# A change to a kernel

A Trainium2 kernel in Tile for eight cores. Each change is traced through the code before it is run; then its result is given, and at the end why.

## The inputs

From the reference program:

~~~python
D_MODEL = 1024
BATCH = 1
SEQ = 1024
DEPTH = 1
N_META = 16
CONF_DIM = D_MODEL
CONF_KERNEL = 31
SSM_EXPAND = 2
D_INNER = SSM_EXPAND * D_MODEL
SSM_HEADDIM = 64
SSM_HEADS = D_INNER // SSM_HEADDIM
SSM_GROUPS = 4
HEADS_PER_GROUP = SSM_HEADS // SSM_GROUPS
D_STATE = 128
SSM_CONV = 7
CHUNK = 128
META_PAD = CHUNK - N_META
XBC_DIM = D_INNER + 2 * SSM_GROUPS * D_STATE
D_FF = -(-8 * D_MODEL // (3 * 256)) * 256
IN_SPLITS = (CONF_DIM, CONF_DIM, D_INNER, D_INNER, SSM_GROUPS * D_STATE, SSM_GROUPS * D_STATE,
             SSM_HEADS, SSM_HEADS, D_MODEL, D_MODEL)
IN_DIM = sum(IN_SPLITS)
EPS = 1e-6
kernel_name = "gated_conformer_bissd_hybrid_block"
_first_inputs = setup_float32
_narrow_inputs = setup_float32
~~~

The reference program's inputs, by name, type and shape, before any split over the cores:

~~~text
x: bfloat16 [1, 1024, 1024]
meta_tokens: bfloat16 [16, 1024]
norm_mix: bfloat16 [1, 1024]
w_in: bfloat16 [1, 1024, 9280]
conv_dw_w: bfloat16 [1, 31, 1024]
conv_dw_b: bfloat16 [1, 1024]
conv_ln_g: bfloat16 [1, 1024]
conv_ln_b: bfloat16 [1, 1024]
conv_out_w: bfloat16 [1, 1024, 1024]
ssm_conv_w: bfloat16 [1, 7, 3072]
ssm_conv_b: bfloat16 [1, 3072]
dt_bias_f: bfloat16 [1, 32]
dt_bias_b: bfloat16 [1, 32]
a_log_f: bfloat16 [1, 32]
a_log_b: bfloat16 [1, 32]
ssm_d: bfloat16 [1, 32]
ssm_norm_w: bfloat16 [1, 2048]
ssm_out_w: bfloat16 [1, 2048, 1024]
w_o: bfloat16 [1, 1024, 1024]
norm_ffn: bfloat16 [1, 1024]
w_gate: bfloat16 [1, 1024, 2816]
w_up: bfloat16 [1, 1024, 2816]
w_down: bfloat16 [1, 2816, 1024]
norm_final: bfloat16 [1024]
~~~

## The kernel

This version passes the check below. Lines that stand in the diff are not repeated here, as marked.

~~~python
import numpy as np
import ml_dtypes
from concourse import mybir
import concourse.bass as bass
from concourse.kernels.custom_comms import mesh
AF = mybir.ActivationFunctionType
OP = mybir.AluOpType
BF = mybir.dt.bfloat16
F32 = mybir.dt.float32
ALL = ("core_a", "core_b", "hbm")
G8 = [list(range(8))]
T = 1040
NEG = -1.0e30
def input_shard_spec():
    return {
        "conv_dw_w": (None, None, ALL),
        "conv_dw_b": (None, ALL),
        "dt_bias_f": (None, ALL),
        "dt_bias_b": (None, ALL),
        "a_log_f": (None, ALL),
        "a_log_b": (None, ALL),
        "ssm_d": (None, ALL),
        "ssm_norm_w": (None, ALL),
    }
def _consts():
    p = np.arange(128)[:, None]
    q = np.arange(128)[None, :]
    tri = np.concatenate([(p <= q), (p >= q), (p > q), (p < q), np.ones((128, 128)), (p == q)], axis=1).astype(np.float32)
    ident = (p == q).astype(np.float32)
# ... lines 30 to 43 stand in the diff
    V, S, P, PE = nc.vector, nc.scalar, nc.gpsimd, nc.tensor
    tri_np, bfc_np = _consts()
    tri_d = nc.inline_tensor(tri_np, name="c_tri")
    bfc_d = nc.inline_tensor(bfc_np, name="c_bf")
    pid = nc.sync.partition_id()
    grp = pid // 2
    from contextlib import ExitStack
    with ExitStack() as es:
        W = es.enter_context(tc.sbuf_pool(name="W", bufs=1))
        X = es.enter_context(tc.sbuf_pool(name="X", bufs=1))
        PS = es.enter_context(tc.psum_pool(name="PS", bufs=8))
        class Reg:
            def __init__(self, pool, start, end):
                self.pool, self.p, self.end, self.start = pool, start, end, start
            def __call__(self, name, shape, dt=BF):
                n = int(np.prod(shape[1:])) * mybir.dt.size(dt)
                n = (n + 31) // 32 * 32
                at = self.p
                self.p += n
                assert self.p <= self.end, (name, self.p, self.end)
                return self.pool.tile(list(shape), dt, name=name, tag=name, offset=at)
        def ps(dt=F32):
# ... lines 66 to 75 stand in the diff
        wt = {}
        for key, w in [("dt", 8), ("gg", 128), ("gv", 128), ("xs", 256), ("B", 128), ("C", 128), ("z", 256), ("gc", 128), ("gs", 128)]:
            wt[key] = R0("w_" + key, [128, 8, w])
        mine = R0("mine", [128, 8, 128])
# ... lines 80 to 87 stand in the diff
        apad = R1("apad", [128, T + 16])
        cv = R1("cv", [128, 4, T])
# ... lines 90 to 99 stand in the diff
        half = R2("half", [128, 8], F32)
        dcol_bf = R2("dcol", [128, 2])
        dtb_bf = R2("dtb", [128, 16])
        D = [R2(f"D{i}", [128, 9, 8], F32) for i in range(8)]
        dec = R2("dec", [128, 9, 8], F32)
        wst = R2("wst", [128, 9, 8], F32)
        Q2 = R2("Q2", [128, 9, 8], F32)
        tri = R2("tri", [128, 768], F32)
        xown = R2("xown", [128, 1024])
        th0 = R2.p
        th = R2("th", [128, 1024])
        vt0 = R2.p
        vT = R2("vT", [128, 8, 264])
        vt1 = R2.p
        vR = R2("vR", [128, 8, 264])
        aR = R2("aR", [128, 8, 128])
        gR = R2("gR", [128, 8, 2, 128])
        mc = R2("mc", [128, 8, 128])
        lns = R2("lns", [128, 4, 128], F32)
        gt0 = R2.p
        VL = R2("VL", [128, 8, 2, 32])
# ... lines 121 to 137 stand in the diff
        nc.scalar.dma_start(out=vrow0[0:8, :], in_=ins["norm_mix"][0].rearrange("(r c) -> r c", c=128))
        nc.scalar.dma_start(out=bfc[:], in_=bfc_d[:, :])
        nc.sync.dma_start(out=xm[0:16], in_=ins["meta_tokens"][:, :])
        def wl(key, o, w, off):
            nc.sync.dma_start(out=wt[key][:, :, o:o + w], in_=win[:, :, bass.ds(off, w)])
        wl("gg", 0, 128, pid * 128 + 1024)
# ... lines 144 to 157 stand in the diff
            ss, rr, r2 = st[:, i:i + 1], st[:, 2 + i:3 + i], st[:, 4 + i:5 + i]
            S.activation(th[:n], t[:n], AF.Square, accum_out=ss[:n])
            V.tensor_scalar(rr[:n], ss[:n], 1.0 / 1024, 1e-6, OP.mult, OP.add)
            P.tensor_tensor(r2[:n], rr[:n], half[:n, 0:1], OP.pow)
            V.tensor_scalar(xsc[:n], t[:n], r2[:n], None, OP.mult)
            pp = ps(BF)
            for k in range(8):
                PE.transpose(pp[:, k * 128:k * 128 + n], xsc[:n, k * 128:(k + 1) * 128], ident[:n, :n])
            V.tensor_tensor(dst, pp[:].rearrange("p (k t) -> p k t", k=8)[:, :, :n],
                            vec0[:].unsqueeze(2).to_broadcast([128, 8, n]), OP.mult)
        pt = ps(BF)
        PE.transpose(pt[:, 0:8], vrow0[0:8, :], ident[0:8, 0:8])
        V.tensor_copy(vec0[:], pt[:, 0:8])
# ... lines 171 to 176 stand in the diff
        def vload(keys, src, n):
            nonlocal rows
            nc.scalar.dma_start(out=vrow[rows:rows + n, :], in_=src)
            for k_, r_ in keys:
                RW[k_] = rows + r_
            rows += n
        sreg = nc.scalar.partition_id()
# ... lines 184 to 194 stand in the diff
        vload([("dwb", 0)], ins["conv_dw_b"][:, :], 1)
        vload([("nf", 0)], ins["norm_ffn"][0].rearrange("(r c) -> r c", c=128), 8)
        vload([("lg", 0)], ins["conv_ln_g"][0].rearrange("(r c) -> r c", c=128), 8)
        vload([("lb", 0)], ins["conv_ln_b"][0].rearrange("(r c) -> r c", c=128), 8)
        vload([("nw", 0)], ins["ssm_norm_w"][0].rearrange("(r c) -> r c", c=128), 2)
        assert rows <= 128
        for i, k in enumerate(["dt_bias_f", "dt_bias_b", "a_log_f", "a_log_b"]):
            nc.scalar.dma_start(out=dtb_bf[:, 4 * i:4 * i + 4], in_=ins[k][0:1, :].to_broadcast([128, 4]))
        nc.scalar.dma_start(out=tri[:], in_=tri_d[:, :])
        sd = ins["ssm_d"][:, :]
        for h in range(4):
            nc.scalar.dma_start(out=dcol_bf[64 * (h % 2):64 * (h % 2) + 64, h // 2:h // 2 + 1],
                                in_=sd[0:1, h:h + 1].to_broadcast([64, 1]))
        pt = ps(BF)
        PE.transpose(pt[:, 0:128], vrow[:], ident)
# ... lines 210 to 220 stand in the diff
        dr, ab, dtt, lnd, adt, cumv, sufv, tmp = [z_[:] for z_ in D]
        P.memset(dr, -60.0)
        P.memset(vT[:, :, 256:264], 0.0)
        P.memset(VL[:], 0.0)
        P.memset(VR[:], 0.0)
        P.memset(VL[:, :, :, 12:24], 1.0)
        P.memset(VR[:, :, :, 0:12], 1.0)
        nega = smalls[:, 32:40]
        S.activation(nega, dtb_bf[:, 8:16], AF.Exp)
        V.tensor_scalar(nega, nega, -1.0, None, OP.mult)
        SEG = [(16, 512), (528, 512)]
        def proj(w, meta):
            outp = []
            for (s, n) in SEG + ([(0, 16)] if meta else []):
                b = ps()
                for k in range(8):
                    r_ = hn[:, (s - 16) // 128:(s - 16) // 128 + 4, k, :] if n == 512 else hm[:, k, :]
                    o_ = b[:].rearrange("p (r t) -> p r t", r=4) if n == 512 else b[:, :16]
                    mm(o_, w[:, k, :], r_, k == 0, k == 7)
                outp.append((b, s, n))
            return outp
        dps = ps()
        for c in range(9):
            n = 128 if c < 8 else 16
            for k in range(8):
                mm(dps[:n, c * 8:c * 8 + 8], hn[:, c, k, :] if c < 8 else hm[:, k, :], wt["dt"][:, k, :], k == 0, k == 7)
        V.tensor_tensor(D[0][:, 0:8, :], dps[:, 0:64].rearrange("p (c e) -> p c e", c=8),
                        dtb_bf[:, 0:8].unsqueeze(1).to_broadcast([128, 8, 8]), OP.add)
        V.tensor_tensor(D[0][:16, 8, :], dps[:16, 64:72], dtb_bf[:16, 0:8], OP.add)
        V.scalar_tensor_tensor(ab, dr, -1.0, dr, OP.mult, OP.min)
        for (bg, s, n), (bv, _, _) in zip(proj(wt["gg"], True), proj(wt["gv"], True)):
# ... lines 252 to 257 stand in the diff
        V.tensor_scalar(tmp, dtt, 1e-18, None, OP.max)
        S.activation(lnd, tmp, AF.Ln)
        V.tensor_tensor(adt, dtt, nega.unsqueeze(1).to_broadcast([128, 9, 8]), OP.mult)
        for i, w in enumerate([wt["xs"][:, :, 0:128], wt["xs"][:, :, 128:256], wt["B"], wt["C"]]):
            for q, (b, s, n) in enumerate(proj(w, True)):
                if q == 0:
# ... lines 264 to 269 stand in the diff
        a4 = adt.rearrange("p c (d h) -> p c d h", d=2)
        mm(cview[:, :, 0], tri[:, 0:128], a4[:, :, 0], True, True)
        mm(cview[:, :, 1], tri[:, 128:256], a4[:, :, 1], True, True)
        mm(sview[:, :, 0], tri[:, 256:384], a4[:, :, 0], True, True)
        mm(sview[:, :, 1], tri[:, 384:512], a4[:, :, 1], True, True)
        mm(cps[:, 144:216], tri[:, 512:640], adt.rearrange("p c e -> p (c e)"), True, True)
        V.tensor_copy(cumv, cps[:, 0:72].rearrange("p (c e) -> p c e", c=9))
        V.tensor_tensor(sufv, cps[:, 72:144].rearrange("p (c e) -> p c e", c=9), lnd, OP.add)
# ... lines 278 to 289 stand in the diff
            for i in range(3):
                o = dst[:, :, :, off + 4 * i:off + 4 * i + 4]
                sv = src[:, 0:8, :].rearrange("p c (d h) -> p c d h", d=2)
                V.tensor_copy(o, sv)
                if i < 2:
# ... lines 295 to 331 stand in the diff
            b = ps()
            for k in range(8):
                mm(b[:].rearrange("p (r t) -> p r t", r=4), wt["z"][:, k, 128 * j:128 * j + 128], hn[:, 4 * q:4 * q + 4, k, :], k == 0, k == 7)
            S.activation(sz[:, j, s - 16:s - 16 + 512], b[:], AF.Silu)
        def g_unit(gi, q):
            b = ps()
# ... lines 338 to 358 stand in the diff
        rtmp = [RD(f"rtmp{i}", [128, 256]) for i in range(2)]
        V.tensor_tensor(sq[:], aR[:], aR[:], OP.mult)
        b = ps()
        for k in range(8):
            mm(b[:, 0:1], aR[:, k], ones[:, 0:1], k == 0, k == 7)
        for k in range(8):
            mm(b[:, 1:2], sq[:, k], ones[:, 0:1], k == 0, k == 7)
        sc = lns[:, 0, 0:16]
        V.tensor_scalar(sc[:, 0:2], b[:, 0:2], 1.0 / 1024, None, OP.mult)
        V.tensor_tensor(sc[:, 2:3], sc[:, 0:1], sc[:, 0:1], OP.mult)
        V.scalar_tensor_tensor(sc[:, 3:4], sc[:, 1:2], 1e-6, sc[:, 2:3], OP.add, OP.subtract)
        P.tensor_tensor(sc[:, 4:5], sc[:, 3:4], half[:, 0:1], OP.pow)
        identf = tri[:, 640:768]
        V.tensor_scalar(lns[:, 1], identf, sc[:, 0:1], None, OP.mult)
        V.tensor_scalar(lns[:, 2], identf, sc[:, 4:5], None, OP.mult)
        b = ps()
        mm(b[:, 0:256], tri[:, 512:640], lns[:, 1:3].rearrange("p a t -> p (a t)"), True, True)
        V.tensor_tensor(ln[:], aR[:], b[:, 0:128].unsqueeze(1).to_broadcast([128, 8, 128]), OP.subtract)
# ... lines 377 to 382 stand in the diff
            return Pst[:, c + 1, 256:512]
        def rec(E, src, c, d0):
            tmp_ = rtmp[d0]
            E.tensor_tensor(tmp_[:].rearrange("p (h q) -> p h q", h=4), src.rearrange("p (h q) -> p h q", h=4),
                            dec[:, c, 4 * d0:4 * d0 + 4].unsqueeze(2).to_broadcast([128, 4, 64]), OP.mult)
            o = Pst[:, c, 256 * d0:256 * d0 + 256]
            E.tensor_tensor(o, tmp_[:], o, OP.add)
        for c in range(7):
            rec(V, SF(c), c, 0)
        for c in range(6, 0, -1):
            rec(P, SB_(c), c, 1)
        ypb = None
        ssb = ps()
        for c in range(8):
            j0 = 16 + c * 128
            ef, eb, m_, m2, cf, cb = sm[c % 2]
            g = ps()
            mm(g[:, 0:128], cv[:, 2, j0:j0 + 128], cv[:, 3, j0:j0 + 128], True, True)
            gs_ = gsm[c % 2]
            S.activation(gs_[:], g[:, 0:128], AF.Copy)
# ... lines 403 to 420 stand in the diff
            for pr in range(2):
                for step in range(3):
                    for hh in range(2):
                        h = 2 * pr + hh
                        o = ypb[pr][64 * hh:64 * hh + 64, (c % 4) * 128:(c % 4) * 128 + 128]
                        last = 2 if c < 7 else 1
                        if step == 0:
                            mm(o, xbt[:, c, 64 * h:64 * h + 64], m2[:, h], True, False)
                        elif step == 1:
                            mm(o, SF(c)[:, 64 * h:64 * h + 64], cf[:, h], False, last == 1)
                        elif c < 7:
                            mm(o, SB_(c)[:, 64 * h:64 * h + 64], cb[:, h], False, True)
            if c % 4 == 3:
                q0 = (c // 4) * 512
                s0 = 4 * (c // 4)
                for pr in range(2):
                    V.scalar_tensor_tensor(vtmp[pr][:], cv[:, pr, 16 + q0:16 + q0 + 512], dcol_bf[:, pr:pr + 1], ypb[pr][:], OP.mult, OP.add)
                    V.tensor_tensor(vtmp[pr][:], vtmp[pr][:], sz[:, pr, q0:q0 + 512], OP.mult)
                    S.activation(vsq[:, pr], vtmp[pr][:], AF.Square)
                    V.tensor_scalar(vT[:, s0:s0 + 4, 128 * pr:128 * pr + 128], vtmp[pr][:].rearrange("p (s t) -> p s t", s=4), vc("nw", pr), None, OP.mult)
                for s in range(4):
                    for pr in range(2):
                        mm(ssb[:, s0 + s:s0 + s + 1], vsq[:, pr, 128 * s:128 * s + 128], ones[:, 0:1], pr == 0, pr == 1)
                V.tensor_copy(vT[:, s0:s0 + 4, 256], ssb[:, s0:s0 + 4])
                V.tensor_tensor(vT[:, s0:s0 + 4, 257], ssb[:, s0:s0 + 4], vT[:, s0:s0 + 4, 256], OP.subtract)
        mesh.tile_mesh_alltoall_device(tc, vR[:], vT[:], replica_groups=G8)
        for hf in range(2):
            b = ps()
# ... lines 449 to 458 stand in the diff
        RV = Reg(X, vt0, vt1)
# ... lines 460 to 477 stand in the diff
        V.tensor_tensor(rsd[:], ident.unsqueeze(1).to_broadcast([128, 4, 128]), sg4[:, 8:12].unsqueeze(2).to_broadcast([128, 4, 128]), OP.mult)
        rb = ps()
        mm(rb[:], ones, rsd[:].rearrange("p g t -> p (g t)"), True, True)
        S.activation(rsb[:], rb[:].rearrange("p (g t) -> p g t", g=4), AF.Copy)
        for g in range(4):
            V.tensor_tensor(vN[:, 2 * g:2 * g + 2], vR[:, 2 * g:2 * g + 2, 0:256].rearrange("p r (a t) -> p r a t", a=2),
                            rsb[:, g].unsqueeze(1).unsqueeze(1).to_broadcast([128, 2, 2, 128]), OP.mult)
        for hf in range(2):
            b = ps()
# ... lines 487 to 493 stand in the diff
        nc.sync.dma_start(out=wd[:], in_=ins["w_down"][0].rearrange("(k p) n -> p k n", p=128))
        for hf in range(2):
            b = ps()
            for k in range(8):
                mm(b[:], mT[:, k], wo[:, k, 512 * hf:512 * hf + 512], k == 0, k == 7)
            V.scalar_tensor_tensor(h2[:, 512 * hf:512 * hf + 512], b[:], 0.5, xown[:, 512 * hf:512 * hf + 512], OP.mult, OP.add)
            S.activation(hb[:, 512 * hf:512 * hf + 512], h2[:, 512 * hf:512 * hf + 512], AF.Copy)
            pp = ps(BF)
            for k in range(4):
                PE.transpose(pp[:, k * 128:(k + 1) * 128], hb[:, 512 * hf + k * 128:512 * hf + (k + 1) * 128], ident)
            V.tensor_tensor(hT[:, 4 * hf:4 * hf + 4], pp[:, 0:512].rearrange("p (k t) -> p k t", k=4),
                            vec[:, RW["nf"] + 4 * hf:RW["nf"] + 4 * hf + 4].unsqueeze(2).to_broadcast([128, 4, 128]), OP.mult)
        S.activation(hj[:], h2[:], AF.Square, accum_out=s2[:, 0:1])
        V.tensor_scalar(s2[:, 1:2], s2[:, 0:1], 1.0 / 1024, 1e-6, OP.mult, OP.add)
        P.tensor_tensor(s2[:, 2:3], s2[:, 1:2], half[:, 0:1], OP.pow)
        h1 = W.tile([128, 2816], BF, name="h1", tag="h1", offset=49152)
        h1T = W.tile([128, 22, 128], BF, name="h1T", tag="h1T", offset=49152 + 5632)
        def ffn_t(nb):
            o = nb * 512
            n = 512 if nb < 5 else 256
            pp = ps(BF)
# ... lines 515 to 530 stand in the diff
        h3 = W.tile([128, 1024], F32, name="h3", tag="h3", offset=49152 + 11264)
        dn = [ps(), ps()]
        for k in range(22):
            for hf in range(2):
                mm(dn[hf][:], h1T[:, k], wd[:, k, 512 * hf:512 * hf + 512], k == 0, k == 21)
        for hf in range(2):
            V.tensor_tensor(h3[:, 512 * hf:512 * hf + 512], dn[hf][:], h2[:, 512 * hf:512 * hf + 512], OP.add)
        S.activation(hj[:], h3[:], AF.Square, accum_out=s2[:, 3:4])
        V.tensor_scalar(s2[:, 4:5], s2[:, 3:4], 1.0 / 1024, 1e-6, OP.mult, OP.add)
        P.tensor_tensor(s2[:, 5:6], s2[:, 4:5], half[:, 0:1], OP.pow)
        V.scalar_tensor_tensor(fin[:], h3[:], s2[:, 5:6], nfb[:], OP.mult, OP.mult)
        allo = X.tile([128, 8, 1024], BF, name="allo", tag="allo", offset=0)
        mesh.tile_mesh_allgather_device(tc, allo[:], fin[:], "R p f -> S p R f", replica_groups=G8)
        nc.sync.dma_start(out=outs[0][0].rearrange("(r p) f -> p r f", p=128), in_=allo[:])
~~~

## The check

Each version is built for the chip and then run in the instruction-level simulator with its race detector on. The run must end, and the outputs must be finite and agree with the reference within bounds. A version can fail by a data race, a semaphore race, a deadlock, NaN or inf, wrong values, a read of memory that it has not written, or a refusal by the build. The simulator fills memory that was never written with NaN and refuses most reads of bytes that still belong to an earlier tile. Tile gives a tile its slot at its first write; tiles of one tag take their slots in the order in which the code first writes them, while other ready work may be reordered; a deadlock over slots is found when the kernel is built.

## Change 1, to the kernel above

~~~diff
--- before.py
+++ after.py
@@ -30,14 +30,12 @@
     maskf = np.where(p <= q, 0.0, NEG)
     maskb = np.where(p >= q, 0.0, NEG)
     r = np.arange(128)
-    onesA = np.zeros((128, 4, 128), np.float32)
-    for i in range(4):
-        onesA[32 * i + 12:32 * i + 24, i, :] = 1.0
-    blk = np.zeros((128, 4), np.float32)
-    blk[r, r // 32] = 1.0
+    onesE = np.zeros((128, 128), np.float32)
+    onesE[r % 32 >= 24, :] = 1.0
     ind = np.zeros((128, 4), np.float32)
     ind[r, r % 4] = 1.0
-    bfc = np.concatenate([ident, maskf, maskb, np.ones((128, 128)), onesA.reshape(128, 512), blk, ind], axis=1)
+    m32 = (p % 32 == np.arange(32)[None, :]).astype(np.float32)
+    bfc = np.concatenate([ident, maskf, maskb, np.ones((128, 128)), onesE, ind, m32], axis=1)
     return tri, bfc.astype(ml_dtypes.bfloat16)
 def kernel(tc, ins, outs):
     nc = tc.nc
@@ -66,10 +64,13 @@
             return PS.tile([128, 512 if dt == F32 else 1024], dt, name="b", tag="b")
         def mm(out, lhsT, rhs, start, stop):
             return PE.matmul(out, lhsT, rhs, start=start, stop=stop)
-        wcs = W.tile([128, 24, 1024], BF, name="wcs", tag="wcs", offset=0)
-        RW_ = Reg(W, 49152, 65536)
-        sm = [[RW_(f"sm{i}_{k}", [128, 4, 128]) for k in range(6)] for i in range(2)]
-        xw = [RW_(f"xw{i}", [128, 2, 4, 64]) for i in range(2)]
+        wc = W.tile([128, 8, 1024], BF, name="wc", tag="wc", offset=0)
+        RS = Reg(W, 16384, 49152)
+        Ss = [RS(f"Ss{i}", [128, 4, T + 8]) for i in range(3)]
+        Sa = W.tile([128, 4, T + 16], BF, name="Sa", tag="Sa", offset=49152)
+        DR = es.enter_context(tc.tile_pool(name="DR", bufs=1, space=bass.MemoryType.DRAM))
+        da = DR.tile([128, T + 16], BF, name="da", tag="da")
+        dx = [DR.tile([128, T + 6], BF, name=f"dx{i}", tag=f"dx{i}") for i in range(4)]
         R0 = Reg(X, 0, 45056)
         hn = R0("hn", [128, 8, 8, 128])
         hm = R0("hm", [128, 8, 16])
@@ -80,8 +81,10 @@
         xm = R0("xm", [128, 1024])
         xsc = R0("xsc", [128, 1024])
         R1 = Reg(X, 45056, 90112)
-        dgc = R1("dgc", [128, 31, 128])
-        dgs = R1("dgs", [128, 28, 128])
+        stat = R1("stat", [128, 64, 32])
+        rd0 = R1.p
+        Ss.append(R1("Ss3", [128, 4, T + 8]))
+        rd1 = R1.p
         raw0 = R1.p
         raw = R1("raw", [128, 4, T + 6])
         raw1 = R1.p
@@ -90,10 +93,13 @@
         sz = R1("sz", [128, 2, 1024])
         xbt = R1("xbt", [128, 9, 384])
         R2 = Reg(X, 90112, 147200)
-        bfc = R2("bfc", [128, 1032])
+        bfc = R2("bfc", [128, 676])
         vrow0 = R2("vrow0", [128, 128])
         vrow = R2("vrow", [128, 128])
         vec0 = R2("vec0", [128, 8], F32)
+        wcol = R2("wcol", [128, 64])
+        gsc = R2("gsc", [128, 16])
+        ecum = R2("ecum", [128, 9, 8], F32)
         vec = R2("vec", [128, 128], F32)
         st = R2("st", [128, 16], F32)
         smalls = R2("smalls", [128, 64], F32)
@@ -121,17 +127,17 @@
         VR = R2("VR", [128, 8, 2, 32])
         R2.p = gt0 + 4096
         ssd0 = R2.p
-        L4 = R2("L4", [128, 4, 4, 128])
+        L4 = R2("L4", [128, 4, 128])
         R4 = R2("R4", [128, 4, 4, 128])
         Pst = R2("Pst", [128, 9, 512])
-        ssd1 = R2.p
+        ssd1 = 147200
         ident = bfc[:, 0:128]
         maskf = bfc[:, 128:256]
         maskb = bfc[:, 256:384]
         ones = bfc[:, 384:512]
-        onesA = bfc[:, 512:1024].rearrange("p (i l) -> p i l", i=4)
-        blk = bfc[:, 1024:1028]
-        ind = bfc[:, 1028:1032]
+        onesE = bfc[:, 512:640]
+        ind = bfc[:, 640:644]
+        m32 = bfc[:, 644:676]
         x = ins["x"][0]
         win = ins["w_in"][0].rearrange("(k p) n -> p k n", p=128)
         nc.sync.dma_start(out=xown[:], in_=x[bass.ds(pid * 128, 128), :])
@@ -144,14 +150,12 @@
         wl("gv", 0, 128, pid * 128)
         wl("dt", 0, 4, pid * 4 + 7168)
         wl("dt", 4, 4, pid * 4 + 7200)
-        wl("xs", 0, 256, pid * 256 + 4096)
-        wl("B", 0, 128, grp * 128 + 6144)
-        wl("C", 0, 128, grp * 128 + 6656)
-        wl("z", 0, 256, pid * 256 + 2048)
-        wl("gc", 0, 128, pid * 128 + 7232)
-        wl("gs", 0, 128, pid * 128 + 8256)
-        nc.sync.dma_start(out=wcs[:, 0:8], in_=ins["conv_out_w"][0].rearrange("(k p) n -> p k n", p=128))
-        nc.sync.dma_start(out=wcs[:, 8:24], in_=ins["ssm_out_w"][0].rearrange("(k p) n -> p k n", p=128))
+        ngate = [0]
+        def gate(src):
+            i = ngate[0]
+            ngate[0] += 1
+            nc.sync.dma_start(out=gsc[0:1, i:i + 1], in_=src)
+            return gsc[0:1, i:i + 1]
         V.memset(half[:], -0.5)
         V.memset(vrow[:], 0.0)
         def norm_t(t, n, dst, i):
@@ -171,6 +175,14 @@
         norm_t(xown, 128, mine[:], 0)
         mesh.tile_mesh_allgather_device(tc, hn[:].rearrange("p r k t -> p r (k t)"), mine[:].rearrange("p k t -> p (k t)"),
                                         "R p f -> S p R f", replica_groups=G8)
+        gate(gate(mine[0:1, 0, 0:1]))
+        wl("xs", 0, 256, pid * 256 + 4096)
+        wl("B", 0, 128, grp * 128 + 6144)
+        wl("C", 0, 128, grp * 128 + 6656)
+        wl("gc", 0, 128, pid * 128 + 7232)
+        wl("gs", 0, 128, pid * 128 + 8256)
+        wl("z", 0, 256, pid * 256 + 2048)
+        nc.sync.dma_start(out=wc[:], in_=ins["conv_out_w"][0].rearrange("(k p) n -> p k n", p=128))
         norm_t(xm, 16, hm[:], 1)
         rows = 0
         RW = {}
@@ -184,11 +196,19 @@
         sg2 = sreg // 2
         sw = ins["ssm_conv_w"][0]
         sbias = ins["ssm_conv_b"][0:1, :]
-        vload([("dww", 0)], ins["conv_dw_w"][0], 31)
-        vload([("sw0", 0)], sw[:, bass.ds(sreg * 256, 128)], 7)
-        vload([("sw1", 0)], sw[:, bass.ds(sreg * 256 + 128, 128)], 7)
-        vload([("sw2", 0)], sw[:, bass.ds(sg2 * 128 + 2048, 128)], 7)
-        vload([("sw3", 0)], sw[:, bass.ds(sg2 * 128 + 2560, 128)], 7)
+        dw = ins["conv_dw_w"][0]
+        for q in range(8):
+            nj = 4 if q < 7 else 3
+            nc.scalar.dma_start(out=vrow[4 * q:4 * q + 4, 0:32 * nj].rearrange("g (j c) -> g j c", c=32),
+                                in_=dw[4 * q:4 * q + nj, :].rearrange("j (g c) -> g j c", c=32))
+        for (r0, ng, co) in [(32, 8, sreg * 256), (48, 4, sg2 * 128 + 2048), (56, 4, sg2 * 128 + 2560)]:
+            for q in range(2):
+                nj = 4 - q
+                nc.scalar.dma_start(out=vrow[r0 + ng * q:r0 + ng * q + ng, 0:32 * nj].rearrange("g (j c) -> g j c", c=32),
+                                    in_=sw[4 * q:4 * q + nj, bass.ds(co, 32 * ng)].rearrange("j (g c) -> g j c", c=32))
+        rows = 64
+        def srow(i, q, g):
+            return 32 + q * 8 + 4 * i + g if i < 2 else 32 + 8 * i + 4 * q + g
         vload([("sb0", 0), ("sb1", 1)], sbias[0, bass.ds(sreg * 256, 256)].rearrange("(r c) -> r c", c=128), 2)
         vload([("sb2", 0)], sbias[:, bass.ds(sg2 * 128 + 2048, 128)], 1)
         vload([("sb3", 0)], sbias[:, bass.ds(sg2 * 128 + 2560, 128)], 1)
@@ -210,11 +230,9 @@
         V.tensor_copy(vec[:], pt[:, 0:128])
         def vc(key, j=0):
             return vec[:, RW[key] + j:RW[key] + j + 1]
-        for k in range(31):
-            V.tensor_scalar(dgc[:, k], ident, vc("dww", k), 0.5, OP.mult, OP.mult)
-        for i in range(4):
-            for k in range(7):
-                V.tensor_scalar(dgs[:, i * 7 + k], ident, vc(f"sw{i}", k), None, OP.mult)
+        V.tensor_scalar(wcol[:, 0:32], vec[:, 0:32], 0.5, None, OP.mult)
+        V.tensor_copy(wcol[:, 32:64], vec[:, 32:64])
+        V.tensor_tensor(stat[:], m32.unsqueeze(1).to_broadcast([128, 64, 32]), wcol[:].unsqueeze(2).to_broadcast([128, 64, 32]), OP.mult)
         P.memset(apad[:, T:T + 16], 0.0)
         P.memset(raw[:, :, 0:3], 0.0)
         P.memset(raw[:, :, T + 3:T + 6], 0.0)
@@ -252,6 +270,12 @@
             tt = th[:, (s - 16) % 1024:(s - 16) % 1024 + n] if n == 512 else smalls[:, 16:32]
             S.activation(tt, bg[:, :n], AF.Tanh, scale=0.5)
             V.scalar_tensor_tensor(apad[:, s:s + n], tt, 1.0, bv[:, :n], OP.add, OP.mult)
+        def bounce(dst, dr_, src, w):
+            nc.sync.dma_start(out=dr_[:, :], in_=src)
+            for j in range(4):
+                nc.sync.dma_start(out=dst[32 * j:32 * j + 32, :, 0:w - 3],
+                                  in_=dr_[:, j:j + w - 3].rearrange("(g c) t -> c g t", c=32))
+        bounce(Sa, da, apad[:], T + 16)
         S.activation(ab, ab, AF.Exp)
         S.activation(ab, ab, AF.Ln, bias=1.0)
         V.scalar_tensor_tensor(dtt, dr, 0.0, ab, OP.max, OP.add)
@@ -264,6 +288,7 @@
                     S.activation(raw[:, i, 3 + s:3 + s + n], b[:, :n], AF.Copy)
                 else:
                     V.tensor_copy(raw[:, i, 3 + s:3 + s + n], b[:, :n])
+            bounce(Ss[i], dx[i], raw[:, i], T + 6)
         cps = ps()
         cview = cps[:, 0:72].rearrange("p (c d h) -> p c d h", c=9, d=2)
         sview = cps[:, 72:144].rearrange("p (c d h) -> p c d h", c=9, d=2)
@@ -278,12 +303,14 @@
         V.tensor_tensor(Q2[:], lnd, cumv, OP.subtract)
         S.activation(dec[:], cps[:, 144:216].rearrange("p (c e) -> p c e", c=9), AF.Exp)
         S.activation(wst[:], sufv, AF.Exp)
+        S.activation(ecum[:], cps[:, 0:72].rearrange("p (c e) -> p c e", c=9), AF.Exp)
         aC = X.tile([128, 1024], BF, name="aC", tag="aC", offset=th0)
         for hf in range(2):
             b = ps()
-            for k in range(31):
-                o = 512 * hf + 1 + k
-                mm(b[:], dgc[:, k], apad[:, o:o + 512], k == 0, k == 30)
+            for q in range(8):
+                for g in range(4):
+                    PE.matmul(b[32 * g:32 * g + 32, :], lhsT=stat[:, 4 * q + g, :], rhs=Sa[:, g, 512 * hf + 1 + 4 * q:512 * hf + 513 + 4 * q],
+                              start=q == 0, stop=q == 7, tile_position=(0, 32 * g))
             S.activation(aC[:, 512 * hf:512 * hf + 512], b[:], AF.Identity, bias=vc("dwb"))
         mesh.tile_mesh_alltoall_device(tc, aR[:], aC[:].rearrange("p (s t) -> p s t", s=8), replica_groups=G8)
         def split(dst, off, src):
@@ -295,37 +322,17 @@
                     V.tensor_tensor(sv, sv, o, OP.subtract)
         split(VL, 0, Q2[:])
         split(VR, 12, cumv)
+        ec = ecum[:, 0:8, :].rearrange("p c (d h) -> p c d h", d=2)
+        V.tensor_copy(VR[:, :, :, 24:28], ec)
+        V.tensor_tensor(VR[:, :, :, 28:32], ec, VR[:, :, :, 24:28], OP.subtract)
         tl, tr = ps(BF), ps(BF)
         for j in range(4):
             PE.transpose(tl[:, j * 128:(j + 1) * 128], VL[:, 2 * j:2 * j + 2].rearrange("p c d r -> p (c d r)"), ident)
             PE.transpose(tr[:, j * 128:(j + 1) * 128], VR[:, 2 * j:2 * j + 2].rearrange("p c d r -> p (c d r)"), ident)
+        V.tensor_copy(L4[:], tl[:, 0:512].rearrange("p (j s) -> p j s", j=4))
         for j in range(4):
-            V.tensor_tensor(L4[:, j], tl[:, j * 128:(j + 1) * 128].unsqueeze(1).to_broadcast([128, 4, 128]),
-                            blk.unsqueeze(2).to_broadcast([128, 4, 128]), OP.mult)
             V.tensor_tensor(R4[:, j], tr[:, j * 128:(j + 1) * 128].unsqueeze(1).to_broadcast([128, 4, 128]),
                             ind.unsqueeze(2).to_broadcast([128, 4, 128]), OP.mult)
-        for i in range(4):
-            for (s, n) in SEG + ([(0, 16)] if i < 3 else []):
-                b = ps()
-                for k in range(7):
-                    mm(b[:, :n], dgs[:, i * 7 + k], raw[:, i, s + k:s + k + n], k == 0, k == 6)
-                S.activation(cv[:, i, s:s + n], b[:, :n], AF.Silu, bias=vc(f"sb{i}"))
-        chunks = [8, 0, 1, 2, 3, 4, 5, 6, 7]
-        def state1(c):
-            n = 128 if c < 8 else 16
-            j0 = 16 + c * 128 if c < 8 else 0
-            b = ps(BF)
-            for i in range(3):
-                PE.transpose(b[:n, i * 128:(i + 1) * 128], cv[:, i, j0:j0 + n], ident)
-            V.tensor_copy(xbt[:n, c, :], b[:n, 0:384])
-            w_ = xw[c % 2]
-            P.tensor_tensor(w_[:n], xbt[:n, c, 0:256].rearrange("p (h q) -> p h q", h=4).unsqueeze(1).to_broadcast([n, 2, 4, 64]),
-                            wst[:n, c, :].rearrange("p (d h) -> p d h", d=2).unsqueeze(3).to_broadcast([n, 2, 4, 64]), OP.mult)
-        def state2(c):
-            n = 128 if c < 8 else 16
-            b2 = ps()
-            mm(b2[:], xbt[:n, c, 256:384], xw[c % 2][:n].rearrange("p d h q -> p (d h q)"), True, True)
-            S.activation(Pst[:, c, :], b2[:], AF.Copy)
         gT = X.tile([128, 8, 2, 128], BF, name="gT", tag="gT", offset=gt0)
         def z_unit(j, q):
             s = SEG[q][0]
@@ -338,21 +345,25 @@
             for k in range(8):
                 mm(b[:].rearrange("p (r t) -> p r t", r=4), wt[["gc", "gs"][gi]][:, k, :], hn[:, 4 * q:4 * q + 4, k, :], k == 0, k == 7)
             S.activation(gT[:, 4 * q:4 * q + 4, gi, :], b[:].rearrange("p (a b) -> p a b", a=4), AF.Tanh, scale=0.5)
-        units = [lambda: g_unit(0, 0), lambda: g_unit(0, 1), lambda: g_unit(1, 0), lambda: g_unit(1, 1),
-                 lambda: z_unit(0, 0), lambda: z_unit(0, 1), lambda: z_unit(1, 0), lambda: z_unit(1, 1), lambda: None]
-        for i, c in enumerate(chunks):
-            state1(c)
-            units[i]()
-            state2(c)
-            if i == 3:
-                mesh.tile_mesh_alltoall_device(tc, gR[:].rearrange("p s g t -> p s (g t)"), gT[:].rearrange("p s g t -> p s (g t)"), replica_groups=G8)
-        wg = X.tile([128, 8, 2816], BF, name="wg", tag="wg", offset=0)
-        nc.sync.dma_start(out=wg[:], in_=ins["w_gate"][0].rearrange("(k p) n -> p k n", p=128))
+        for gi in range(2):
+            for q in range(2):
+                g_unit(gi, q)
+        mesh.tile_mesh_alltoall_device(tc, gR[:].rearrange("p s g t -> p s (g t)"), gT[:].rearrange("p s g t -> p s (g t)"), replica_groups=G8)
+        for i in range(4):
+            for (s, n) in SEG + ([(0, 16)] if i < 3 else []):
+                b = ps()
+                for q in range(2):
+                    for g in range(4):
+                        PE.matmul(b[32 * g:32 * g + 32, :n], lhsT=stat[:, srow(i, q, g), :], rhs=Ss[i][:, g, s + 4 * q:s + 4 * q + n],
+                                  start=q == 0, stop=q == 1, tile_position=(0, 32 * g))
+                S.activation(cv[:, i, s:s + n], b[:, :n], AF.Silu, bias=vc(f"sb{i}"))
+        wso = W.tile([128, 16, 1024], BF, name="wso", tag="wso", offset=16384)
+        nc.sync.dma_start(out=wso[:], in_=ins["ssm_out_w"][0].rearrange("(k p) n -> p k n", p=128))
         RR = Reg(X, raw0, raw1)
         ln = RR("ln", [128, 8, 128])
         sq = RR("sq", [128, 8, 128])
         aN = RR("aN", [128, 8, 128])
-        RD = Reg(X, 45056, 45056 + 7936)
+        RD = Reg(X, rd0, rd1)
         gsm = [RD(f"gsm{i}", [128, 128]) for i in range(2)]
         vtmp = [RD(f"vtmp{i}", [128, 512]) for i in range(2)]
         vsq = RD("vsq", [128, 2, 512])
@@ -377,6 +388,32 @@
         V.tensor_tensor(ln[:], ln[:], b[:, 128:256].unsqueeze(1).to_broadcast([128, 8, 128]), OP.mult)
         for k in range(8):
             S.activation(aN[:, k], ln[:, k], AF.Silu, scale=vc("lg", k), bias=vc("lb", k))
+        RW_ = Reg(W, 49152, 65536)
+        sm = [[RW_(f"sm{i}_{k}", [128, 4, 128]) for k in range(6)] for i in range(2)]
+        xw = [RW_(f"xw{i}", [128, 2, 4, 64]) for i in range(2)]
+        chunks = [8, 0, 1, 2, 3, 4, 5, 6, 7]
+        def state1(c):
+            n = 128 if c < 8 else 16
+            j0 = 16 + c * 128 if c < 8 else 0
+            b = ps(BF)
+            for i in range(3):
+                PE.transpose(b[:n, i * 128:(i + 1) * 128], cv[:, i, j0:j0 + n], ident)
+            V.tensor_copy(xbt[:n, c, :], b[:n, 0:384])
+            w_ = xw[c % 2]
+            P.tensor_tensor(w_[:n], xbt[:n, c, 0:256].rearrange("p (h q) -> p h q", h=4).unsqueeze(1).to_broadcast([n, 2, 4, 64]),
+                            wst[:n, c, :].rearrange("p (d h) -> p d h", d=2).unsqueeze(3).to_broadcast([n, 2, 4, 64]), OP.mult)
+        def state2(c):
+            n = 128 if c < 8 else 16
+            b2 = ps()
+            mm(b2[:], xbt[:n, c, 256:384], xw[c % 2][:n].rearrange("p d h q -> p (d h q)"), True, True)
+            S.activation(Pst[:, c, :], b2[:], AF.Copy)
+        units = [lambda: z_unit(0, 0), lambda: z_unit(0, 1), lambda: z_unit(1, 0), lambda: z_unit(1, 1)] + [lambda: None] * 5
+        for i, c in enumerate(chunks):
+            state1(c)
+            units[i]()
+            state2(c)
+        wg = X.tile([128, 8, 2816], BF, name="wg", tag="wg", offset=0)
+        nc.sync.dma_start(out=wg[:], in_=ins["w_gate"][0].rearrange("(k p) n -> p k n", p=128))
         def SF(c):
             return Pst[:, 8 if c == 0 else c - 1, 0:256]
         def SB_(c):
@@ -403,18 +440,18 @@
             j = c // 2
             for d0, e_, msk, cc in [(0, ef, maskf, cf), (1, eb, maskb, cb)]:
                 i = (c % 2) * 2 + d0
+                r0 = 32 * i
+                R_ = R4[r0:r0 + 32, j].rearrange("p h l -> p (h l)")
                 b = ps()
-                R_ = R4[:, j].rearrange("p h l -> p (h l)")
                 mm(b[:], ident, msk.unsqueeze(1).to_broadcast([128, 4, 128]), True, False)
-                mm(b[:], L4[:, j, i], R_, False, True)
+                PE.matmul(b[:], lhsT=L4[r0:r0 + 32, j], rhs=R_, start=False, stop=True, tile_position=(r0, 0))
                 S.activation(e_[:], b[:].rearrange("p (h l) -> p h l", h=4), AF.Exp)
                 if d0 == 1 and c == 7:
                     continue
                 b = ps()
-                mm(b[:], onesA[:, i], R_, True, True)
-                S.activation(cc[:], b[:].rearrange("p (h l) -> p h l", h=4), AF.Exp)
-                V.tensor_tensor(cc[:], cc[:], cv[:, 3, j0:j0 + 128].unsqueeze(1).to_broadcast([128, 4, 128]), OP.mult)
-            V.tensor_tensor(m_[:], ef[:], eb[:], OP.add)
+                PE.matmul(b[:], lhsT=onesE[r0:r0 + 32, :], rhs=R_, start=True, stop=True, tile_position=(r0, 0))
+                V.tensor_tensor(cc[:], b[:].rearrange("p (h l) -> p h l", h=4), cv[:, 3, j0:j0 + 128].unsqueeze(1).to_broadcast([128, 4, 128]), OP.mult)
+            P.tensor_tensor(m_[:], ef[:], eb[:], OP.add)
             V.tensor_tensor(m2[:], m_[:], gs_[:].unsqueeze(1).to_broadcast([128, 4, 128]), OP.mult)
             if c % 4 == 0:
                 ypb = [ps(), ps()]
@@ -449,10 +486,11 @@
             for dt4 in range(4):
                 dd = 4 * hf + dt4
                 for k in range(8):
-                    mm(b[:, dt4 * 128:dt4 * 128 + 128], wcs[:, k, dd * 128:dd * 128 + 128], aN[:, k], k == 0, k == 7)
+                    mm(b[:, dt4 * 128:dt4 * 128 + 128], wc[:, k, dd * 128:dd * 128 + 128], aN[:, k], k == 0, k == 7)
             V.scalar_tensor_tensor(mc[:, 4 * hf:4 * hf + 4], gR[:, 4 * hf:4 * hf + 4, 0, :], 1.0, b[:].rearrange("p (s t) -> p s t", s=4), OP.add, OP.mult)
         wo = W.tile([128, 8, 1024], BF, name="wo", tag="wo", offset=49152)
         wu = X.tile([128, 8, 2816], BF, name="wu", tag="wu", offset=45056)
+        gate(vR[0:1, 0, 0:1])
         nc.sync.dma_start(out=wo[:], in_=ins["w_o"][0].rearrange("(k p) n -> p k n", p=128))
         nc.sync.dma_start(out=wu[:], in_=ins["w_up"][0].rearrange("(k p) n -> p k n", p=128))
         RB = Reg(X, ssd0, ssd1)
@@ -460,18 +498,18 @@
         RG = Reg(X, gt0, gt0 + 4096)
         nfb = RB("nfb", [128, 1024])
         h2 = RB("h2", [128, 1024], F32)
+        hb = RB("hb", [128, 1024])
+        hT = RB("hT", [128, 8, 128])
+        sg0 = RB.p
         vN = RB("vN", [128, 8, 2, 128])
         mT = RB("mT", [128, 8, 128])
-        hb = RB("hb", [128, 1024])
-        hT = RB("hT", [128, 8, 128])
         hj = X.tile([128, 1024], BF, name="hj", tag="hj", offset=th0)
-        sg = [RG(f"sg{i}", [128, 512]) for i in range(2)]
         fin = RG("fin", [128, 1024])
         rsd = RV("rsd", [128, 4, 128])
         rsb = RV("rsb", [128, 4, 128])
         sg4 = RV("sg4", [128, 16], F32)
         s2 = RV("s2", [128, 8], F32)
-        nc.sync.dma_start(out=nfb[:], in_=ins["norm_final"][:].unsqueeze(0).to_broadcast([128, 1024]))
+        nc.scalar.dma_start(out=nfb[:], in_=ins["norm_final"][:].unsqueeze(0).to_broadcast([128, 1024]))
         V.tensor_reduce(sg4[:, 0:4], vR[:, :, 256:258].rearrange("p (g r) e -> p g r e", g=4), mybir.AxisListType.XY, OP.add)
         V.tensor_scalar(sg4[:, 4:8], sg4[:, 0:4], 1.0 / 512, 1e-6, OP.mult, OP.add)
         P.tensor_tensor(sg4[:, 8:12], sg4[:, 4:8], half[:, 0:4], OP.pow)
@@ -487,7 +525,7 @@
             for dt4 in range(4):
                 dd = 4 * hf + dt4
                 for k in range(16):
-                    mm(b[:, dt4 * 128:dt4 * 128 + 128], wcs[:, 8 + k, dd * 128:dd * 128 + 128], vN[:, k // 2, k % 2], k == 0, k == 15)
+                    mm(b[:, dt4 * 128:dt4 * 128 + 128], wso[:, k, dd * 128:dd * 128 + 128], vN[:, k // 2, k % 2], k == 0, k == 15)
             V.scalar_tensor_tensor(mT[:, 4 * hf:4 * hf + 4], gR[:, 4 * hf:4 * hf + 4, 1, :], 1.0, b[:].rearrange("p (s t) -> p s t", s=4), OP.add, OP.mult)
             V.tensor_tensor(mT[:, 4 * hf:4 * hf + 4], mT[:, 4 * hf:4 * hf + 4], mc[:, 4 * hf:4 * hf + 4], OP.add)
         wd = W.tile([128, 22, 1024], BF, name="wd", tag="wd", offset=0)
@@ -515,16 +553,20 @@
             for q in range(n // 128):
                 PE.transpose(pp[:, q * 128:(q + 1) * 128], h1[:, o + q * 128:o + (q + 1) * 128], ident)
             S.activation(h1T[:, 4 * nb:4 * nb + n // 128], pp[:, :n].rearrange("p (a t) -> p a t", t=128), AF.Copy)
-        for nb in range(6):
+        sg = X.tile([128, 2816], BF, name="sg", tag="sg", offset=sg0)
+        def ff(w, nb):
             o = nb * 512
             n = 512 if nb < 5 else 256
-            bg, bu = ps(), ps()
+            b_ = ps()
             for k in range(8):
-                mm(bg[:, :n], hT[:, k], wg[:, k, o:o + n], k == 0, k == 7)
-            for k in range(8):
-                mm(bu[:, :n], hT[:, k], wu[:, k, o:o + n], k == 0, k == 7)
-            S.activation(sg[nb % 2][:, :n], bg[:, :n], AF.Silu, scale=s2[:, 2:3])
-            V.scalar_tensor_tensor(h1[:, o:o + n], bu[:, :n], s2[:, 2:3], sg[nb % 2][:, :n], OP.mult, OP.mult)
+                mm(b_[:, :n], hT[:, k], w[:, k, o:o + n], k == 0, k == 7)
+            return b_, o, n
+        for nb in range(6):
+            bg, o, n = ff(wg, nb)
+            S.activation(sg[:, o:o + n], bg[:, :n], AF.Silu, scale=s2[:, 2:3])
+        for nb in range(6):
+            bu, o, n = ff(wu, nb)
+            V.scalar_tensor_tensor(h1[:, o:o + n], bu[:, :n], s2[:, 2:3], sg[:, o:o + n], OP.mult, OP.mult)
             if nb:
                 ffn_t(nb - 1)
         ffn_t(5)
~~~

### Trace

1. The hunks in order.
- Constants: `onesA` and `blk` go; `onesE` and `m32` come; `bfc` shrinks to 676 columns.
- W pool: `wcs` becomes `wc` (0 to 16384), `Ss0..2` from 16384, `Sa` at 49152; DRAM tiles `da` and `dx0..3`.
- X pool: `dgc`/`dgs` become `stat` and `Ss3`; R2 gains `wcol`, `gsc`, `ecum`; `L4` shrinks.
- Loads: weight loads move behind `gate`; `vrow` rows 0 to 63 get a tap-stacked layout.
- `stat` is built; `bounce` fills `Sa` and `Ss[i]`; both convolutions use four 32-column tiles.
- `ecum` enters `VR[..., 24:32]`; R4 stays, L4 is one copy; gates and state work move; `wso` is loaded over `Ss0..2`.
- The SSD loop uses 32-row tiles; one add goes to GpSimd.
- Tail: `wc`/`wso`, a second gate, buffer order in RB, `sg` as one tile, gate and up passes split.

2. `bfc` width: 128·3 + 128 + 128 + 4 + 32 = 676. The slices are ones 384:512, `onesE` 512:640, `ind` 640:644, `m32` 644:676. They match the concatenation order.

3. Do the R2 sums hold? Bytes up to `gt0`: 1376+256+256+32+128+32+288+512+64+256+32+32+32 = 3296. D is 2304, dec/wst/Q2 864, tri 3072, xown and th 4096, vT and vR 8448, aR 2048, gR 4096, mc 2048, lns 2048. The total is 32320, so `gt0` = 122432 and `ssd0` = 126528. RB needs 16384 and has 147200 − 126528 = 20672. `sg` begins at 126528 + 10240 and ends at 142400. It fits.

4. R1: 4096 + 8384 + 8384 + 2112 + 8320 + 4096 + 6912 = 42304 of 45056. RD needs 512 + 2048 + 2048 + 1024 = 5632 inside the 8384 of `Ss3`. `Ss0..2` need 25152 of 32768. `RW_` needs 14336 of 16384. All fit.

5. Is the stacked weight right for the 31-tap convolution? `vrow[4q+g, 32j+c]` receives `dw[4q+j, 32g+c]`. The transpose gives `vec[32j+c, 4q+g]`, and `stat[p, 4q+g, c']` is half that value where p % 32 = c'. For q = 7 only j = 0..2 is loaded; the j = 3 block stays zero from `V.memset(vrow[:], 0.0)`. With rhs row 32j+c holding `apad[32g+c, t+j]`, the tap is 4q+j at column 512·hf+1+4q. That is the old `o = 512 * hf + 1 + k`. Weights agree.

6. Are all columns of `Sa` that are read also written? `bounce(Sa, da, apad[:], T + 16)` has w = 1056 and writes columns 0 to 1052 (`0:w - 3`, w − 3 = 1053). The reads end at 512·hf + 513 + 4q, for hf = 1 and q = 7 that is 512 + 513 + 28 = 1053 exclusive. The last column is 1052. It closes exactly. The source `dr_[:, 3:1056]` stays within 1056 columns, and `apad` is filled by the projection over 0 to 1039 plus `P.memset(apad[:, T:T + 16], 0.0)`.

7. The same question for `Ss[i]`. `bounce(Ss[i], dx[i], raw[:, i], T + 6)` has w = 1046, so each of the four DMAs writes `dst[32 * j:32 * j + 32, :, 0:w - 3]`, columns 0 to 1042. The tile has T + 8 = 1048 columns, so columns 1043 to 1047 are untouched by these lines.

8. The reads are `Ss[i][:, g, s + 4 * q:s + 4 * q + n]`. First trip: s = 16, q = 0, columns 16 to 527. Then s = 16, q = 1: 20 to 531. Then s = 528, q = 0: 528 to 1039. Then s = 528, q = 1: 532 to 1043. The end is 1044 exclusive, one beyond the written 1043. The meta trip reads 0 to 19. So column 1043 is read in every group g, for i = 0 to 3, in the second segment.

9. Does anything else write column 1043? The memsets touch `apad` and `raw`, not `Ss`. The matching `raw` needs 1043 + 3 = 1046 for j = 3, one beyond its 1046 columns; this explains the copy's width but leaves the column empty. A zero weight does not excuse it: for j = 0 to 2 the taps 4 to 6 are real weights on this column, and a zero times NaN is NaN anyway.

10. Could those bytes hold finite data of an earlier tile? `Ss0` lies in W at 16384, where the only lower tile is `wc`, ending at 16384. `wso` and `wd` cover that range only later. For g = 0, column 1043 is at byte 16384 + 2086, written by nobody. The simulator therefore supplies NaN there.

11. Where it goes: the matmul has K = 128 and N = 512, so column 511 of bank `b` sums 128 products with NaN for all 32 channels of each group. `S.activation(cv[:, i, s:s + n], b[:, :n], AF.Silu, ...)` puts NaN in `cv[:, 0, 1039]`, the last token. It then enters `xbt` chunk 7 and the score products.

12. Can the build stop it sooner? The slice lies inside the declared 1048 columns, so it is no out-of-bounds access. Tile positions (0, 32g) match output partitions 32g, as the Trainium skill's TensorE page requires; the four `start=q == 0` matmuls lie in different quadrants, so their cleared regions are separate as its PSUM page states. In the SSD loop the row position r0 matches the operand starts, and the operands are legal.

13. The remaining places. `srow` gives 32+8q+4i+g for i < 2, and 48+4q+g or 56+4q+g otherwise, matching the loads. `VL` columns 24 to 31 are zero, so `ecum` rows add nothing to the L4 product; `onesE` picks exactly those rows. `P.tensor_tensor(m_...)` has only SBUF operands. `cc` has one PSUM input. `gate` writes `gsc` before it is read. `sg` covers `vN` and `mT`, whose last readers come earlier, and Tile orders the reuse.

14. Weighing: the one certain fault is column 1043 of each `Ss`, met on every schedule at the second segment of the short convolution. By nature it is a read of unwritten bytes within a live, partly written tile; no earlier tile owns them, so it would show as the NaN that fills them, through PSUM into `cv`. Forecast: the version fails with NaN on the way, with the unwritten-read label as the near alternative.

Verdict before the run: it produces NaN or inf (chance of passing: 4 in 100).

### Result

The version read memory that it had not written, or went out of bounds.

~~~text
concourse.bass_interp.WorkerFailure: Worker process crashed during simulation: 1 (exit code 1), 2 (exit code 1), 3 (exit code 1), 4 (exit code 1), 5 (exit code 1), 6 (exit code 1), 7 (exit code 1), 8 (exit code 1)
Worker 1 raised RuntimeError: Attempt to read data for sbuf tensor Ss0_106 (id: 7) accessed memory that's partially uninitialized
(The other workers' errors are in this exception's `raised`, and on stderr.)
~~~

## Trying a fix

Steps 7 to 9 found it: `Ss0_106` is `Ss0`, whose column 1043 the second tap group reads and `bounce` never writes. A repair must supply real values to row blocks 0 to 2 and finite ones to block 3, so `raw` and `dx` need more zeroed columns.

~~~diff
--- before.py
+++ after.py
@@ -71,5 +71,5 @@
         DR = es.enter_context(tc.tile_pool(name="DR", bufs=1, space=bass.MemoryType.DRAM))
         da = DR.tile([128, T + 16], BF, name="da", tag="da")
-        dx = [DR.tile([128, T + 6], BF, name=f"dx{i}", tag=f"dx{i}") for i in range(4)]
+        dx = [DR.tile([128, T + 8], BF, name=f"dx{i}", tag=f"dx{i}") for i in range(4)]
         R0 = Reg(X, 0, 45056)
         hn = R0("hn", [128, 8, 8, 128])
@@ -87,5 +87,5 @@
         rd1 = R1.p
         raw0 = R1.p
-        raw = R1("raw", [128, 4, T + 6])
+        raw = R1("raw", [128, 4, T + 8])
         raw1 = R1.p
         apad = R1("apad", [128, T + 16])
@@ -236,5 +236,5 @@
         P.memset(apad[:, T:T + 16], 0.0)
         P.memset(raw[:, :, 0:3], 0.0)
-        P.memset(raw[:, :, T + 3:T + 6], 0.0)
+        P.memset(raw[:, :, T + 3:T + 8], 0.0)
         dr, ab, dtt, lnd, adt, cumv, sufv, tmp = [z_[:] for z_ in D]
         P.memset(dr, -60.0)
@@ -289,5 +289,5 @@
                 else:
                     V.tensor_copy(raw[:, i, 3 + s:3 + s + n], b[:, :n])
-            bounce(Ss[i], dx[i], raw[:, i], T + 6)
+            bounce(Ss[i], dx[i], raw[:, i], T + 8)
         cps = ps()
         cview = cps[:, 0:72].rearrange("p (c d h) -> p c d h", c=9, d=2)
~~~

With w = 1048, `bounce` writes columns 0 to 1044, and its j = 3 source ends at 1048, inside the widened tiles. The reads end at column 1043. `raw` grows from 8368 to 8384 bytes, which rounding to 32 already reserved, so no later offset moves. The added columns are zero. What remains is a fault later in the kernel that the early stop hid, for instance in the 32-row products or the reused buffers; their arithmetic checks out, so a pass is likely. Chance of passing: 85 in 100.

The patched version passed the check.

The run confirms that the cause was right and that nothing it hid fails the check; the patched version was not run on a chip. The patch cures the fault: the last column read now holds the zero padding. It adds no order and gives up only four more bytes per row in `raw` and `dx`, with all of the change kept. `Sa` needs no such mend, because its copy already ends at column 1052.

## Why change 1 failed

The rule that decides the case comes from the message: the simulator refuses a matmul's read of bytes in a live tile that were never written, even inside its declared shape. The earlier kernel read `raw` directly, tap by tap, up to column 528 + 6 + 512 = 1046 exclusive, its exact width, all of it written.

A chip would be harmed too (not run). Rows j = 0 to 2 multiply taps 4 to 6 by leftover SBUF bytes at the last token, so its result depends on whatever lies there.

The trace in hindsight. The cause was reached, but the predicted symptom was wrong: the run stopped at the read itself. Steps 7 and 8 decided it. Step 10's "The simulator therefore supplies NaN there" does not describe the outcome, since the read is refused. Step 11's account of NaN reaching `cv` was therefore never met. Step 14, "it would show as the NaN that fills them", is false for the same reason, although it named the unwritten read as the near alternative. The byte sums in steps 3 and 4, the counts in step 6 and the row map in step 13 recount correctly, and the patched version passed with them unchanged. The result settles that padding within a declared shape is no protection.

To carry over. When a tap-shifted copy replaces a direct convolution read and the taps are grouped in fours, compare the last column that the last group reads with the last column the copy writes, and the source column that the largest shift then needs with the width of the source. A tile declared wide enough does not fill its tail.
